# A change to a kernel

A Trainium2 kernel in Tile. Each change is traced through the code before it is run; then its result is given, and at the end why.

## The inputs

From the reference program:

~~~python
D_MODEL = 1024
BATCH = 1
SEQ = 256
DEPTH = 2
N_MIXERS = 2
N_LAYERS_A = (DEPTH + 1) // 2
N_LAYERS_B = DEPTH // 2
FOX_HEADS = 16
FOX_HEAD_DIM = D_MODEL // FOX_HEADS
Q_BLOCK = 128
FOX_IN = 4 * D_MODEL + FOX_HEADS
RET_HEADS = 4
RET_QK_DIM = D_MODEL // RET_HEADS
RET_V_DIM = 2 * D_MODEL // RET_HEADS
RET_CHUNK = 128
RET_IN = 2 * RET_HEADS * RET_QK_DIM + 2 * RET_HEADS * RET_V_DIM
N_GROUPS = 4
EXPERTS_PER_GROUP = 8
N_EXPERTS = N_GROUPS * EXPERTS_PER_GROUP
TOP_K = 2
EXPERT_FF = D_MODEL // 2
MOE_BLOCK = 128
EPS = 1e-6
NEG_INF = -1e30
ROPE_BASE = 10000.0
F32 = jnp.float32
CTX_LEN = 256
GRID_W = 64
MLSTM_HEADS = 4
MLSTM_HEAD_DIM = D_MODEL // 8
MLSTM_WIDTH = MLSTM_HEADS * MLSTM_HEAD_DIM
MLSTM_CHUNK = 128
FORGET_BIAS = 4.0
SGU_GROUPS = 4
SGU_WIDTH = D_MODEL // 4
SGU_CHUNK = 128
CONV_WIDTH = D_MODEL // 4
CONV_K = 31
MIX_WIDTH = MLSTM_WIDTH + SGU_WIDTH + CONV_WIDTH
FFN_HIDDEN = int(math.ceil(8 * D_MODEL / 3 / 256)) * 256
Q_OFF = 0
def setup_inputs(seed=0):
    out = dict(first_inputs(seed))
    for name, value in second_inputs(seed + 1).items():
        if name != "x":
            out[name + "_2"] = value
    return out
def setup_inputs(seed=0):
    import zlib
    import numpy as np
    out = dict(_drawn_inputs(seed))
    spreads = {}
    factors = {'ret_gn_gain': 4.829,
     'norm_mix': 3.15,
     'router_group_b': 5.827,
     'router_expert_b': 5.181,
     'norm1_g_2': 5.398,
     'mlstm_g_2': 39.253,
     'sgu_ln_g_2': 8.0,
     'sgu_ln_b_2': 8.0,
     'sgu_b_2': 8.0,
     'conv_b_2': 8.0,
     'conv_ln_g_2': 50.571,
     'conv_ln_b_2': 42.326,
     'norm2_g_2': 6.537,
     'final_g_2': 8.921}
    for name, (base, spread) in spreads.items():
        noise = np.random.default_rng([zlib.crc32(name.encode()), seed]).standard_normal(out[name].shape)
        drawn = base * np.exp(spread * noise) if base else spread * noise
        out[name] = __import__('jax').numpy.asarray(drawn.astype(out[name].dtype))
    for name, factor in factors.items():
        out[name] = (out[name] * factor).astype(out[name].dtype)
    return out
~~~

## The kernel

This version passes the check below. Parts that the changes do not touch are left out, as marked.

~~~python
import math
from contextlib import ExitStack, contextmanager
import numpy as np
import concourse.bass as bass
import concourse.tile as tile
from concourse import mybir
F32 = mybir.dt.float32
F32R = mybir.dt.float32r
I32 = mybir.dt.int32
U32 = mybir.dt.uint32
AF = mybir.ActivationFunctionType
ALU = mybir.AluOpType
AX = mybir.AxisListType
PSUM = bass.MemoryType.PSUM
D, T, P = 1024, 256, 128
EPS = 1e-6
# ... lines 17 to 53 left out
class Net:
    def __init__(self, tc, I, out, es, nw=6, dbg=None):
        self.tc, self.nc, self.I, self.out, self.es = tc, tc.nc, I, out, es
# ... lines 57 to 59 left out
        self.wp = pool("wp", nw)
        self.sm = pool("sm", 2)
# ... lines 62 to 68 left out
    def g(self):
        return self.pg.tile([P, 512], F32, tag="g", name="psg")
    def m(self):
        return self.pm.tile([P, 1024], F32, tag="m", name="psm")
    def two(self, mode):
        if mode == "f":
            return self.g(), self.g()
        t = self.m()
        return t[:, 0:512], t[:, 512:1024]
    def wload(self, src):
        rows, cols = src.shape
        w = self.wp.tile([P, 2048], F32, tag="w", name="w")
# ... lines 81 to 86 stand in the diff
        self.nc.sync.dma_start(v, src.rearrange("e p c -> p e c"))
        return v
    def copy(self, o, i, eng=None):
        if eng is None:
            self.flip ^= 1
            eng = "a" if self.flip else "v"
        if eng == "a":
            self.nc.scalar.copy(o, i)
        elif eng == "v":
            self.nc.vector.tensor_copy(o, i)
        else:
            self.nc.gpsimd.tensor_copy(o, i)
    def affine(self, o, i, scale, bias=None, eng=None):
        if eng is None:
            self.flip ^= 1
            eng = "a" if self.flip else "v"
        if eng == "a":
            self.nc.scalar.activation(o, i, AF.Identity, scale=scale, bias=0.0 if bias is None else bias)
        elif bias is None:
            self.nc.vector.tensor_scalar(o, i, scale, None, op0=ALU.mult)
        else:
            self.nc.vector.tensor_scalar(o, i, scale, bias, op0=ALU.mult, op1=ALU.add)
    def split(self, pool, tag, src, shape=None):
        nc = self.nc
        shape = shape or list(src.shape)
        h = pool.tile(shape, F32R, tag=tag + "h", name=tag + "h")
        l = pool.tile(shape, F32R, tag=tag + "l", name=tag + "l")
        nc.scalar.copy(h, src)
        eng = nc.gpsimd if tag == "w" and self.early > 0 else nc.vector
        self.early -= tag == "w"
        eng.tensor_tensor(l, src, h.bitcast(F32), op=ALU.subtract)
        return h, l
    def wparts(self, w, mode):
        k, c = w.shape[1], w.shape[2]
        if mode == "f":
            return ([w[:, j, :] for j in range(k)],)
        hs, ls = [], []
        kn = 1024 // c
        for k0 in range(0, k, kn):
            n = min(kn, k - k0)
            h, l = self.split(self.ws, "w", w[:, k0:k0 + n, :], [P, n, c])
            hs += [h[:, j, :] for j in range(n)]
            ls += [l[:, j, :] for j in range(n)]
        return hs, ls
# ... lines 131 to 147 stand in the diff
        nc, v = self.nc, self.nc.vector
        s2 = self.sm.tile([P, 2], F32, tag="s2", name="s2")
        for h in range(2):
            j, i = junk[:, b, h * 512:(h + 1) * 512], x[:, b, h * 512:(h + 1) * 512]
            if h == 0 or b == 0:
                nc.scalar.activation(j, i, AF.Square, accum_out=s2[:, h:h + 1])
            else:
                v.scalar_tensor_tensor(j, i, 1.0, i, op0=ALU.mult, op1=ALU.mult, accum_out=s2[:, h:h + 1])
        ss = self.sm.tile([P, 1], F32, tag="ss", name="ss")
        v.tensor_tensor(ss, s2[:, 0:1], s2[:, 1:2], op=ALU.add)
        return self.rstd(ss, D)
    def transposed(self, xn, b, cb):
        for kk in range(2):
            ps = self.g()
            for c in range(4):
                k = 4 * kk + c
                self.nc.tensor.transpose(ps[:, c * P:(c + 1) * P], xn[:, b, k * P:(k + 1) * P], self.ident)
# ... lines 165 to 171 stand in the diff
        if mode == "f" or shift is not None:
            t = pool.tile([P, 8, T], F32, tag=tag + "t", name="xt")
        if mode == "r":
            h = pool.tile([P, 8, T], F32R, tag=tag + "h", name="xh")
            l = pool.tile([P, 8, T], F32R, tag=tag + "l", name="xl")
        def put(k, ps, cols):
            for c in range(2):
                g, j = scale[:, k + c:k + c + 1], k + c
                if t is not None:
                    self.affine(t[:, j, cols], ps[:, c], g, shift[:, j:j + 1], "av"[c])
                else:
                    nc.scalar.activation(h[:, j, cols], ps[:, c], AF.Copy, scale=g)
                    v.scalar_tensor_tensor(l[:, j, cols], ps[:, c], g, h[:, j, cols].bitcast(F32),
                                           op0=ALU.mult, op1=ALU.subtract)
# ... lines 186 to 207 stand in the diff
        mm = [(a[:, k, :], x[:, k, :]) for k in range(8) for a, x in self.pairs(wp, xin)]
        for i, (a, x) in enumerate(mm):
            nc.tensor.matmul(ps[:16, :T], a, x, start=i == 0, stop=i == len(mm) - 1)
        gr = pool.tile([16, T], F32, tag="gr", name="gr")
        nc.scalar.activation(gr, ps[:16, :T], AF.Identity, bias=bias)
        ps = self.g()
        for b in range(2):
            nc.tensor.transpose(ps[:, b * 16:b * 16 + 16], gr[:, b * P:(b + 1) * P], self.ident[:16, :16])
        gc = pool.tile([P, 2, 16], F32, name="gc")
        nc.vector.tensor_copy(gc, ps[:, :32].rearrange("p (b c) -> p b c", b=2))
        return gc
    def fs(self, xin, wsrc, cb, mode):
        n = wsrc.shape[1]
        for n0 in range(0, n, 256):
# ... lines 222 to 224 left out
            for c in range(nn // P):
                o = ps[:, c * T:(c + 1) * T]
                mm = [(a[k][:, c * P:(c + 1) * P], x[:, k, :]) for k in range(8) for a, x in self.pairs(w, xin)]
# ... lines 228 to 232 left out
    def ts(self, xin, wsrc, cb, mode, nk=8, width=512):
        n = wsrc.shape[1]
        for n0 in range(0, n, width):
            ps = [self.g(), self.g()]
            step = 2048 // width
            for k0 in range(0, nk, step):
                kn = min(step, nk - k0)
                w = self.wparts(self.wload(wsrc[k0 * P:(k0 + kn) * P, n0:n0 + width]), mode)
                for b in range(2):
                    mm = [(x[:, k0 + k, b * P:(b + 1) * P], a[k]) for k in range(kn) for x, a in self.pairs(xin, w)]
# ... lines 243 to 250 left out
    def logsig(self, z, shape, tag):
        nc, v = self.nc, self.nc.vector
        t = lambda n: self.sm.tile(shape, F32, tag=tag + n, name=tag + n)
        e, u, w, c, o = t("e"), t("u"), t("w"), t("c"), t("o")
        v.scalar_tensor_tensor(e, z, -1.0, z, op0=ALU.mult, op1=ALU.max)
        nc.scalar.activation(e, e, AF.Exp, scale=-1.0)
# ... lines 257 to 264 left out
    def setup(self):
        nc, I, cp = self.nc, self.I, self.cp
# ... lines 267 to 272 left out
        self.x = cp.tile([P, 2, D], F32, name="x")
        for b in range(2):
            nc.sync.dma_start(self.x[:, b, :], I["x"][0, b * P:(b + 1) * P, :])
        r0 = self.wp.tile([P, 2048], F32, tag="w", name="rows0")[:16, :P]
# ... lines 277 to 284 left out
    def setup2(self):
        nc, I, cp = self.nc, self.I, self.cp
        rows = lambda a: a.rearrange("(r p) -> r p", p=P)
        r1 = self.wp.tile([P, 2048], F32, tag="w", name="rows1")[:80, :P]
        cols = cp.tile([P, 80], F32, name="cols")
        o = 0
        for n, src in [("norm_ffn", I["norm_ffn"]), ("norm1", I["norm1_g_2"]), ("norm2", I["norm2_g_2"]),
                       ("c", I["c_2"]), ("cc", I["c_ctx_2"]), ("gn", I["ret_gn_gain"])]:
            f = src.flatten() if len(src.shape) > 1 else src
            k = f.shape[0] // P
# ... lines 295 to 304 left out
        sg = self.sm.tile([P, 16], F32, name="sg16")
        nc.scalar.activation(sg, cols[:, 48:64], AF.Silu)
        nc.vector.tensor_copy(self.cc[:, :, 0:2], sg.rearrange("p (i k) -> p k i", i=2))
        self.ctx = cp.tile([P, 2, D], F32, name="ctx")
        nc.sync.dma_start(self.ctx, I["ctx_2"][0].rearrange("(b p) d -> p b d", p=P))
# ... lines 310 to 312 left out
    def setup_layer(self, l):
        nc, I, cp = self.nc, self.I, self.cp
        rows = lambda a: a.rearrange("(r p) -> r p", p=P)
        r = self.wp.tile([P, 2048], F32, tag="w", name="rows2")[:98, :P]
        b = I["b_in_2"][l]
        for n, (o, src) in enumerate([(0, b[0:2048]), (16, b[SGU_OFF:IN2]), (24, I["mlstm_g_2"][l]), (28, I["conv_b_2"][l]),
                                      (30, I["conv_ln_g_2"][l]), (32, I["conv_ln_b_2"][l])]):
            nc.sync.dma_start(r[o:o + src.shape[0] // P, :], rows(src))
# ... lines 321 to 332 left out
        self.l2[l] = dict(bq=c[:, 0:4], bk=ks, bo=c[:, 12:16], bu=c[:, 16:18], ba=c[:, 20:22], bg=c[:, 22:24],
                          mg=c[:, 24:28], cb=c[:, 28:30], cg=c[:, 30:32], cbb=c[:, 32:34],
                          cw=c[:, 34:96].rearrange("p (t c) -> p t c", c=2), gate_b=gb)
    def row_vectors(self, l, pool):
        nc, I, b = self.nc, self.I, self.I["b_in_2"][l]
        rb = pool.tile([P, 512 + 256 * 3 + 256], F32, name="rb")
        bc = lambda a, n: a.rearrange("(o n) -> o n", o=1).to_broadcast([n, a.shape[0]])
        nc.sync.dma_start(rb[:, 0:512], bc(b[1024:1536], P))
        nc.sync.dma_start(rb[:, 512:768], bc(b[SGU_OFF + 256:SGU_OFF + 512], P))
        nc.sync.dma_start(rb[:, 768:1024], bc(I["sgu_ln_g_2"][l], P))
        nc.sync.dma_start(rb[:, 1024:1280], bc(I["sgu_ln_b_2"][l], P))
        for g in range(4):
            nc.sync.dma_start(rb[g % 2 * 64:g % 2 * 64 + 64, 1280 + g // 2 * P:1280 + g // 2 * P + P],
                              bc(I["sgu_b_2"][l, g], 64))
        return dict(bv=rb[:, 0:512], sbv=rb[:, 512:768], lng=rb[:, 768:1024], lnb=rb[:, 1024:1280],
                    sb=rb[:, 1280:1536].rearrange("p (c q) -> p c q", c=2))
    def fox(self):
        nc, I, x = self.nc, self.I, self.x
        w_in, w_out = I["fox_w_in"][0], I["fox_w_out"][0]
        with ExitStack() as es:
# ... lines 353 to 358 left out
            xin = self.normed(fp, x, self.col("norm_mix", 0), None, "r")
# ... lines 360 to 362 left out
            def put(dst, scale):
                def cb(j, ps):
                    for s in range(2):
                        self.affine(dst[:64, 2 * j + s, :], ps[s * 64:(s + 1) * 64, :], scale)
                return cb
            yield from self.fs(xin, w_in[:, 0:1024], put(qa, 0.125), "r")
            z = self.sixteen(fp, xin, w_in[:, 4096:4112], bf, "r")
            lf = self.logsig(z, [P, 2, 16], "fl")
            kproj = self.fs(xin, w_in[:, 1024:2048], put(ka, 1.0), "r")
# ... lines 372 to 384 left out
            ct = f2.tile([16, 2, T], F32, tag="sc", name="ct", bufs=3)
# ... lines 386 to 390 left out
            va = fp.tile([P, 2, D], F32, name="va")
            vproj = self.ts(xin, w_in[:, 2048:3072], lambda b, n0, ps: self.copy(va[:, b, n0:n0 + 512], ps), "r")
# ... lines 393 to 395 left out
            ot = fp.tile([P, 8, T], F32, tag="xn", name="ot")
# ... lines 397 to 401 left out
            for _ in self.fs(xin, w_in[:, 3072:4096], lambda j, ps: self.copy(sg[:, j, :], ps), "r"):
# ... lines 403 to 417 left out
    def fox_heads(self, fp, f2, qa, ka, va, ot, masks):
        nc, v = self.nc, self.nc.vector
        parts = ((0, 128), (128, 384))
        def softmax(hp):
            ps = self.m()
            sc = f2.tile([P, 2, 384], F32, tag="sc", name="sc", bufs=3)
            mx = self.sm.tile([P, 4], F32, tag="fmx", name="fmx")
            su = self.sm.tile([P, 4], F32, tag="fsu", name="fsu")
            for s in range(2):
# ... lines 427 to 429 left out
                for i, (a, e) in enumerate(parts):
                    v.tensor_tensor_reduce(sc[:, s, a:e], o[:, a:e], masks[i], 1.0, NEG,
                                           op0=ALU.add, op1=ALU.max, accum_out=mx[:, 2 * s + i:2 * s + i + 1])
            v.tensor_scalar(mx, mx, -1.0, None, op0=ALU.mult)
            for s in range(2):
                for i, (a, e) in enumerate(parts):
                    j = 2 * s + i
                    self.last_exp = nc.scalar.activation(sc[:, s, a:e], sc[:, s, a:e], AF.Exp, bias=mx[:, j:j + 1],
                                                         accum_out=su[:, j:j + 1])
            v.reciprocal(su, su)
            for s in range(2):
                for i, (a, e) in enumerate(parts):
                    v.tensor_scalar(sc[:, s, a:e], sc[:, s, a:e], su[:, 2 * s + i:2 * s + i + 1], None, op0=ALU.mult)
            return sc
        def values(hp, sc):
            pt, pT = self.m(), f2.tile([P, 2, 384], F32, tag="pT", name="pT")
            po = self.g()
            for s in range(2):
                q = pt[:, s * 512:s * 512 + 384]
                for i in range(3):
                    nc.tensor.transpose(q[:, i * P:(i + 1) * P], sc[:, s, i * P:(i + 1) * P], self.ident)
# ... lines 451 to 456 left out
        held = []
# ... lines 458 to 463 left out
    def add_to(self, x):
        def cb(b, n0, ps):
            o = x[:, b, n0:n0 + ps.shape[1]]
            self.nc.vector.tensor_tensor(o, o, ps, op=ALU.add)
        return cb
    def choose(self, mp, L):
        nc, v = self.nc, self.nc.vector
        t = lambda n, *s, d=F32: mp.tile([P, 2] + list(s), d, name=n)
        grp = self.cst[:, C_GRP:C_GRP + 32]
        i8 = self.cst[:, C_I8:C_I8 + 8]
        def top(src, n):
            val, idx, f = t(n + "v", 8), t(n + "i", 8, d=U32), t(n + "f", 8)
            for b in range(2):
                v.max(out=val[:, b, :], in_=src[:, b, :])
            for b in range(2):
                v.max_index(out=idx[:, b, :], in_max=val[:, b, :], in_values=src[:, b, :])
            v.tensor_copy(f, idx)
            return val, f
        gv, gi = top(L[:, :, 0:8], "tg")
        sel, ein = t("sel", 32), t("ein", 8)
        for b in range(2):
            v.scalar_tensor_tensor(sel[:, b, :], grp, gi[:, b, 0:1], L[:, b, 8:40], op0=ALU.is_equal, op1=ALU.mult)
# ... lines 486 to 494 left out
    def spread(self, out, gi, w8):
        grp = self.cst[:, C_GRP:C_GRP + 32].rearrange("p (g i) -> p g i", g=4)
        for b in range(2):
            self.nc.vector.scalar_tensor_tensor(out[:, b, :].rearrange("p (g i) -> p g i", g=4), grp, gi[:, b, 0:1],
                                                w8[:, b:b + 1, :].to_broadcast([P, 4, 8]), op0=ALU.is_equal, op1=ALU.mult)
    def gates_of(self, mp, gv, gi, ev, ei):
        nc, v = self.nc, self.nc.vector
        t = lambda n, *s: mp.tile([P, 2] + list(s), F32, name=n)
        def softmax(val, n, name):
# ... lines 504 to 506 left out
            for b in range(2):
                nc.scalar.activation(p[:, b, :], val[:, b, 0:n], AF.Exp, bias=neg[:, b:b + 1], accum_out=s[:, b:b + 1])
            v.reciprocal(s, s)
            v.tensor_tensor(p, p, s.rearrange("p (b o) -> p b o", o=1).to_broadcast([P, 2, n]), op=ALU.mult)
# ... lines 511 to 516 left out
        v.tensor_tensor(g2, pe[:, :, 0:2], r.rearrange("p (b o) -> p b o", o=1).to_broadcast([P, 2, 2]), op=ALU.mult)
# ... lines 518 to 525 left out
    def moe(self, l):
        nc, I, x, v = self.nc, self.I, self.x, self.nc.vector
        w_gu, w_down = I["expert_w_gu"][l], I["expert_w_down"][l]
        with ExitStack() as es:
            pool = lambda n, b: es.enter_context(self.tc.tile_pool(name=n + str(l), bufs=b))
            mp, m2 = pool("mp", 1), pool("m2", 2)
            gain = self.col("norm_ffn", l)
# ... lines 533 to 536 left out
            v.tensor_tensor(wr, wr, gain.rearrange("p (k o) -> p k o", o=1).to_broadcast([P, 8, 40]), op=ALU.mult)
            br = mp.tile([P, 40], F32, name="br")
            nc.gpsimd.memset(br[:, 4:8], -3e38)
            nc.sync.dma_start(br[:, 0:4], I["router_group_b"][l:l + 1, :].to_broadcast([P, 4]))
            nc.sync.dma_start(br[:, 8:40], I["router_expert_b"][l:l + 1, :].to_broadcast([P, 32]))
# ... lines 542 to 544 left out
            xn = mp.tile([P, 2, D], F32, name="xn")
            rs = [self.rms(x, b, xn) for b in range(2)]
# ... lines 547 to 554 left out
            L = mp.tile([P, 2, 40], F32, name="L")
            for b in range(2):
                v.scalar_tensor_tensor(L[:, b, :], ps[:, b * 40:b * 40 + 40], rs[b], br, op0=ALU.mult, op1=ALU.add)
            for b in range(2):
                nc.scalar.activation(xn[:, b, :], x[:, b, :], AF.Copy, scale=rs[b])
            M, *top = self.choose(mp, L)
# ... lines 561 to 567 left out
            def places(e0, e1):
                n = e1 - e0
                for b in range(2):
                    v.tensor_tensor(oh[:, b, e0:e1], rk[:, b, e0:e1].rearrange("p (e o) -> p e o", o=1).to_broadcast([P, n, CAP]),
                                    self.cst[:, C_IOTA:C_IOTA + 32].rearrange("p (o s) -> p o s", o=1).to_broadcast([P, n, CAP]),
                                    op=ALU.is_equal)
            def gather(q):
                xg = m2.tile([P, 8, P], F32, tag="xg", name="xg")
                e0 = 4 * q
                for kk in range(2):
                    ps = self.g()
                    for c in range(4):
                        k = 4 * kk + c
                        for b in range(2):
                            nc.tensor.matmul(ps[:, c * P:(c + 1) * P], xn[:, b, k * P:(k + 1) * P],
                                             oh[:, b, e0:e0 + 4, :].rearrange("p e s -> p (e s)"), start=b == 0, stop=b == 1)
                    for c in range(4):
                        k = 4 * kk + c
                        self.affine(xg[:, k, :], ps[:, c * P:(c + 1) * P], gain[:, k:k + 1])
# ... lines 587 to 591 left out
            ps = self.g()
            nc.tensor.matmul(ps[:, 0:32], self.ones, M[:, 0, :], start=True, stop=False)
            nc.tensor.matmul(ps[:, 0:32], self.ones, M[:, 1, :], start=False, stop=True)
            cnt = mp.tile([P, 33], F32, name="cnt")
            v.tensor_copy(cnt[:, 0:32], ps[:, 0:32])
            v.tensor_reduce(cnt[:, 32:33], cnt[:, 0:32], axis=AX.X, op=ALU.max)
            cnti = mp.tile([P, 33], I32, name="cnti")
            v.tensor_copy(cnti, cnt)
            gov = mp.tile([P, 2, 32], F32, name="gov")
            v.scalar_tensor_tensor(gov, rk, float(CAP), G, op0=ALU.is_gt, op1=ALU.mult)
            self.tap("M%d" % l, M)
            self.tap("G%d" % l, G)
# ... lines 604 to 609 stand in the diff
                for b in range(2):
                    nc.gpsimd.tensor_tensor(og[:, b], oh[:, b, e0:e0 + 4, :],
                                            G[:, b, e0:e0 + 4].rearrange("p (e o) -> p e o", o=1).to_broadcast([P, 4, CAP]),
                                            op=ALU.mult)
                ps = self.g()
                for b in range(2):
                    nc.tensor.transpose(ps[:, b * P:b * P + P], og[:, b].rearrange("p e s -> p (e s)"), self.ident)
                sgt = m2.tile([P, T], F32, tag="sgt", name="sgt")
                self.copy(sgt, ps[:, 0:T])
                gu = self.m()
                for k in range(8):
                    ws = [self.wload2(w_gu[4 * q + 2 * j:4 * q + 2 * j + 2, k * P:(k + 1) * P, :]) for j in range(2)]
# ... lines 622 to 654 left out
            self.overflow(l, mp, m2, xn, gov, cnti, gain)
    def overflow(self, l, mp, m2, xn, gov, cnti, gain):
        nc, I, x, v, tc = self.nc, self.I, self.x, self.nc.vector, self.tc
        top = nc.values_load(cnti[0:1, 32:33], min_val=0, max_val=T)
        with tc.If(top > CAP):
            xT = mp.tile([P, 8, T], F32, tag="big", name="oxT")
            for b in range(2):
                self.transposed(xn, b, lambda k, ps: [self.affine(xT[:, k + c, b * P:(b + 1) * P], ps[:, c], gain[:, k + c:k + c + 1])
# ... lines 663 to 695 left out
    def retention(self):
        nc, I, x, v = self.nc, self.I, self.x, self.nc.vector
        w_in, w_out = I["ret_w_in"][0], I["ret_w_out"][0]
        with ExitStack() as es:
            pool = lambda n, b: es.enter_context(self.tc.tile_pool(name=n, bufs=b))
            self.ws = pool("rws", 3)
            rp, r2 = pool("rp", 1), pool("r2", 2)
            xin = self.normed(rp, x, self.col("norm_mix", 1), None, "r", tag="rx")
# ... lines 704 to 707 left out
            for dst, c0 in ((qr, 0), (kr, 1024)):
                hold = []
                def rot(j, ps):
# ... lines 711 to 714 left out
                    a = r2.tile([P, 2, T], F32, tag="ra", name="ra")
                    s = r2.tile([P, 2, T], F32, tag="rb", name="rb")
# ... lines 717 to 721 left out
                yield from self.fs(xin, w_in[:, c0:c0 + 1024], rot, "r")
            sc = []
            for h in range(4):
# ... lines 725 to 729 left out
                s = rp.tile([P, 384], F32, name="sc%d" % h)
                v.tensor_tensor(s, ps[:, :384], rt[:, 2 * T + h * 384:2 * T + h * 384 + 384], op=ALU.mult)
                sc.append(s)
            og = rp.tile([P, 2, 4, 512], F32, tag="xn", name="og")
            for h in range(4):
                vh = r2.tile([P, 2, 512], F32, tag="vh", name="vh")
                yield from self.ts(xin, w_in[:, 2048 + h * 512:2560 + h * 512], lambda b, n0, ps: self.copy(vh[:, b, :], ps), "r")
                for b in range(2):
                    ps = self.g()
                    if b == 0:
                        nc.tensor.matmul(ps, sc[h][:, 0:128], vh[:, 0, :], start=True, stop=True)
                    else:
                        nc.tensor.matmul(ps, sc[h][:, 128:256], vh[:, 0, :], start=True, stop=False)
                        nc.tensor.matmul(ps, sc[h][:, 256:384], vh[:, 1, :], start=False, stop=True)
                    mv = self.bn(ps)
                    rs = self.rstd(mv[:, 1:2], 1)
                    v.tensor_scalar(og[:, b, h, :], ps, mv[:, 0:1], rs, op0=ALU.subtract, op1=ALU.mult)
                def gate(b, n0, ps):
                    s = r2.tile([P, 512], F32, tag="sl", name="sl")
                    nc.scalar.activation(s, ps, AF.Silu)
                    nc.gpsimd.tensor_tensor(og[:, b, h, :], og[:, b, h, :], s, op=ALU.mult)
                yield from self.ts(xin, w_in[:, 4096 + h * 512:4608 + h * 512], gate, "r")
# ... lines 752 to 755 left out
            for j in range(8):
# ... lines 757 to 761 left out
                t = r2.tile([P, 2, T], F32, tag="ra", name="yt")
# ... lines 763 to 768 left out
            for n0 in range(0, D, 512):
# ... lines 770 to 780 left out
    def bn(self, src):
        st = self.sm.tile([P, 6], F32, tag="bns", name="bns")
        mv = self.sm.tile([P, 2], F32, tag="bnm", name="bnm")
        self.nc.vector.bn_stats(st, src)
        self.nc.vector.bn_aggr(mv, st)
        return mv
    def mods(self, l):
        nc, I, v = self.nc, self.I, self.nc.vector
        rows = [self.cp.tile([P, 512], F32, name="modr%d%d" % (l, n)) if n else
                self.wp.tile([P, 2048], F32, tag="w", name="modr")[:, :512] for n in range(3)]
# ... lines 791 to 812 left out
        sc = self.cp.tile([P, 2, 2, 8], F32, name="msc%d" % l)
        for w, (o, n) in enumerate(((8, "norm1"), (32, "norm2"))):
            for i in range(2):
                v.scalar_tensor_tensor(sc[:, w, i, :], mT[:, o:o + 8, i], 1.0, self.col(n, l), op0=ALU.add, op1=ALU.mult)
        sh = self.cp.tile([P, 2, 2, 8], F32, name="msh%d" % l)
        for w, o in enumerate((0, 24)):
            v.tensor_copy(sh[:, w], mT[:, o:o + 8, :].rearrange("p k i -> p i k"))
        self.l2[l]["sc"], self.l2[l]["sh"] = sc, sh
    def gate(self, l, w, i, pool):
        n, j0 = ((1, 0), (2, 2))[w]
        t = pool.tile([P, D], F32, tag="kt", name="gate")
        for h in range(2):
            r = 32 * (j0 + h) + i
            ps = self.g()
            self.nc.tensor.matmul(ps, self.ident[:, r:r + 1].to_broadcast([P, P]), self.l2[l]["mrow"][n],
# ... lines 828 to 839 stand in the diff
            yp = bp.tile([P, 4, 94] if grid else [P, 2, 286], F32, name="yp%d" % i)
            nc.gpsimd.memset(yp, 0.0)
            y1 = bp.tile([P, T], F32, tag="gr", name="y1") if grid else None
            ag = bp.tile([P, 2, T], F32, tag="ag", name="ag")
            yield from self.fs(xin, w_in[:, CONV_OFF + 256:CONV_OFF + 512], lambda j, ps: nc.scalar.activation(
                ag[:, j, :], ps, AF.Sigmoid, bias=L["bg"][:, j:j + 1]), mode)
            def glu(j, ps):
                r4 = lambda a: a.rearrange("p (r w) -> p r w", r=4)
                a, s = ps, ag[:, j, :]
                o = y1 if grid else yp[:, j, 15:271]
                if grid and j == 0:
                    o, a, s = yp[:, :, 15:79], r4(a), r4(s)
                v.scalar_tensor_tensor(o, a, L["ba"][:, j:j + 1], s, op0=ALU.add, op1=ALU.mult)
            pre = self.gates(bp, gc)
            yield
            yield from self.fs(xin, w_in[:, CONV_OFF:CONV_OFF + 256], glu, mode)
            acc = self.conv_taps(L, grid, bp, yp, y1)
# ... lines 857 to 862 stand in the diff
            kT[:, j, :], ps, 128.0 ** -0.5, L["bk"][:, j:j + 1], eng="a"), mode)
        va = bp.tile([P, 2, 4, 129], F32, name="va")
        nc.gpsimd.memset(va[:, :, :, 128:129], 1.0)
        yield from self.ts(xin, w_in[:, 1024:1536], lambda b, n0, ps: v.tensor_tensor(
            va[:, b, :, 0:128], ps.rearrange("p (h e) -> p h e", h=4), L["bv"].rearrange("p (h e) -> p h e", h=4), op=ALU.add), mode)
        kt = bp.tile([P, 2, 4, P], F32, name="kt")
        for b in range(2):
            ps = self.g()
            for h in range(4):
                nc.tensor.transpose(ps[:, h * P:(h + 1) * P], kT[:, h, b * P:(b + 1) * P], self.ident)
            self.copy(kt[:, b], ps.rearrange("p (h e) -> p h e", h=4))
        if full:
            yield from self.fs(xin, w_in[:, 0:512], lambda j, ps: self.affine(qT[:, j, :], ps, 1.0, L["bq"][:, j:j + 1], "a"), mode)
        yield from self.mlstm(l, i, mode, bp, b2, pre, qT, kT, kt, va, full)
        if not full:
            return
        uT = bp.tile([P, 2, T], F32, name="uT")
        yield from self.fs(xin, w_in[:, SGU_OFF:SGU_OFF + 256], lambda j, ps: nc.scalar.activation(
            uT[:, j, :], ps, AF.Gelu_apprx_tanh, bias=L["bu"][:, j:j + 1]), mode)
        yT = bp.tile([P, 8, T], F32, tag="xn", name="yT")
        conv = self.conv_norm(L, bp, acc, yT, mode)
        next(conv)
        vn = bp.tile([P, 2, 256], F32, name="vn")
        def sguv(b, n0, ps):
            v.tensor_tensor(vn[:, b, :], ps, L["sbv"], op=ALU.add)
            nc.scalar.activation(vn[:, b, :], vn[:, b, :], AF.Gelu_apprx_tanh)
            mv = self.bn(vn[:, b, :])
            rs = self.rstd(mv[:, 1:2], 1)
            v.tensor_scalar(vn[:, b, :], vn[:, b, :], mv[:, 0:1], rs, op0=ALU.subtract, op1=ALU.mult)
            nc.gpsimd.tensor_tensor(vn[:, b, :], vn[:, b, :], L["lng"], op=ALU.mult)
            nc.gpsimd.tensor_tensor(vn[:, b, :], vn[:, b, :], L["lnb"], op=ALU.add)
        yield from self.ts(xin, w_in[:, SGU_OFF + 256:SGU_OFF + 512], sguv, mode, width=256)
        next(conv, None)
        sO = bp.tile([P, 4, T], F32, name="sO")
        yield from self.fs(xin, w_in[:, 1536:2048], lambda j, ps: nc.scalar.activation(
            sO[:, j, :], ps, AF.Sigmoid, bias=L["bo"][:, j:j + 1]), mode)
        self.sgu(l, L, bp, vn, uT, yT, mode)
# ... lines 900 to 910 left out
        self.post(l, L, bp, sO, yT)
# ... lines 912 to 915 left out
        for hh in halves:
            ps = {h: [self.g(), self.g()] for h in hh}
            for k0 in (4, 0):
                for h in hh:
                    w = self.wparts(self.wload(w_out[k0 * P:(k0 + 4) * P, h * 512:(h + 1) * 512]), mode)
                    for b in range(2):
# ... lines 922 to 924 left out
                        if k0 == 0:
                            t = b2.tile([P, 512], F32, tag="w1", name="res")
# ... lines 927 to 930 left out
    def ffn(self, l, i, mode, bp, b2):
        nc, I, v, L = self.nc, self.I, self.nc.vector, self.l2[l]
        x = self.x if i == 0 else self.ctx
        xin = self.normed(bp, x, L["sc"][:, 1, i], L["sh"][:, 1, i], mode)
        w_gu, w_dn = I["w_gu_2"][l], I["w_down_2"][l]
        acc = [self.m(), self.m()] if mode == "r" else None
        nr = FFN // 256
        todo = None
        def down(r, hin):
            w = self.wparts(self.wload(w_dn[r * 256:(r + 1) * 256, :]), mode)
            for b in range(2):
                for half in range(2):
                    o = acc[b][:, half * 512:(half + 1) * 512] if acc else self.g()
                    mm = [(h[:, k, b * P:(b + 1) * P], a[k][:, half * 512:(half + 1) * 512])
                          for k in range(2) for h, a in self.pairs(hin, w)]
                    for n, (h, a) in enumerate(mm):
                        nc.tensor.matmul(o, h, a, start=(r == 0 or not acc) and n == 0,
                                         stop=(r == nr - 1 or not acc) and n == len(mm) - 1)
                    if not acc:
                        t = b2.tile([P, 512], F32, tag="w1", name="res")
                        xs = x[:, b, half * 512:(half + 1) * 512]
                        v.tensor_tensor(t, o, g2[:, half * 512:(half + 1) * 512], op=ALU.mult)
                        nc.gpsimd.tensor_tensor(xs, xs, t, op=ALU.add)
        for r in range(nr):
            h = b2.tile([P, 2, T], F32, tag="w0", name="ffh")
            yield from self.fs(xin, w_gu[:, r * 256:(r + 1) * 256],
                               lambda j, ps: nc.scalar.activation(h[:, j, :], ps, AF.Silu), mode)
            yield from self.fs(xin, w_gu[:, FFN + r * 256:FFN + (r + 1) * 256],
                               lambda j, ps: v.tensor_tensor(h[:, j, :], h[:, j, :], ps, op=ALU.mult), mode)
            if r == 0:
                g2 = self.gate(l, 1, i, bp)
            hin = self.split(b2, "ff", h) if mode == "r" else (h,)
            if todo:
                down(*todo)
                yield
            todo = (r, hin)
        down(*todo)
        yield
        if acc:
            for b in range(2):
                for half in range(2):
                    add = acc[b][:, half * 512:(half + 1) * 512]
                    t = b2.tile([P, 512], F32, tag="w1", name="res")
                    xs = x[:, b, half * 512:(half + 1) * 512]
                    v.tensor_tensor(t, add, g2[:, half * 512:(half + 1) * 512], op=ALU.mult)
                    v.tensor_tensor(xs, xs, t, op=ALU.add)
    def gates(self, bp, gc):
# ... lines 978 to 993 left out
        for d in range(2):
            for c in range(2):
                ps = self.g()
                for h in range(4):
                    nc.tensor.matmul(ps[:, h * P:(h + 1) * P], u[:, d, c, h:h + 1].to_broadcast([P, P]), self.ident,
                                     start=True, stop=True)
                j = bp.tile([P, P], F32, tag="mxj", name="mxj")
                for h in range(4):
                    v.tensor_tensor_reduce(j, ps[:, h * P:(h + 1) * P], (self.low, self.up)[d], 1.0, NEG,
                                           op0=ALU.add, op1=ALU.max, accum_out=mx[:, d, c, h:h + 1])
        return bc, u, mx
    def mlstm(self, l, i, mode, bp, b2, pre, qT, kT, kt, va, full):
        nc, v = self.nc, self.nc.vector
        bc, u, mx = pre
        L = self.l2[l]
        if i == 1:
            st = L["state"] = dict(m=self.cp.tile([P, 2, 4], F32, name="mst%d" % l),
# ... lines 1011 to 1013 left out
        else:
            st, zero = L["state"], False
        hs = None
        if full:
            hs = self.hs = bp.tile([P, 2, 4, P], F32, name="hs")
        for step in range(2):
            last = i == 0 and step == 1
# ... lines 1021 to 1026 left out
            if full:
                for d in range(2):
                    c = ch[d]
                    cols = slice(c * P, (c + 1) * P)
# ... lines 1031 to 1039 left out
                    for h in range(4):
                        nc.tensor.matmul(ps[:, h * P:(h + 1) * P], nr[:, h:h + 1].to_broadcast([P, P]), self.ident,
                                         start=True, stop=True)
                    E = b2.tile([P, 4, P], F32, tag="w0", name="E")
                    mask = (self.up, self.low)[d].rearrange("p (o q) -> p o q", o=1).to_broadcast([P, 4, P])
# ... lines 1045 to 1050 left out
                    num = b2.tile([P, 4, 129], F32, tag="w1", name="num")
                    if not zero:
                        pq = self.two(mode)
                        for hp in range(2):
# ... lines 1055 to 1058 left out
                            for s in range(2):
                                h = 2 * hp + s
                                nc.scalar.activation(num[:, h, :], ps[:, s * 129:(s + 1) * 129], AF.Copy, scale=wi[:, h:h + 1])
# ... lines 1062 to 1076 left out
                    dnb = dn.rearrange("p (h o) -> p h o", o=1).to_broadcast([P, 4, P])
# ... lines 1078 to 1083 left out
            if last:
                return
            ps = self.g()
            for d in range(2):
                r = (127, 0)[d]
                nc.tensor.matmul(ps[:, d * 8:d * 8 + 8], self.ident[:, r:r + 1].to_broadcast([P, P]),
# ... lines 1090 to 1103 left out
            for d in range(2):
                v.tensor_tensor(mn[:, d], lastc[:, d, 0], lastc[:, d, 1], op=ALU.add)
                ks = b2.tile([P, 4, P], F32, tag="w0", name="ks")
                v.tensor_tensor(ks, kt[:, ch[d]], kw[:, d].rearrange("p (h o) -> p h o", o=1).to_broadcast([P, 4, P]), op=ALU.mult)
# ... lines 1108 to 1119 left out
            st, zero = dict(m=mn, c=cn), False
            yield
    def sgu(self, l, L, bp, vn, uT, yT, mode):
# ... lines 1123 to 1131 left out
        for c in range(2):
# ... lines 1133 to 1139 left out
            v.tensor_tensor(o, ps[:, 0:256].rearrange("p (b q) -> p b q", b=2),
                            L["sb"][:, c:c + 1, :].to_broadcast([P, 2, P]), op=ALU.add)
            nc.gpsimd.tensor_tensor(yT[:, 4 + c, :], yT[:, 4 + c, :], uT[:, c, :], op=ALU.mult)
    def conv_taps(self, L, grid, bp, yp, y1):
        nc, v = self.nc, self.nc.vector
        cw, cb = L["cw"], L["cb"]
        acc = bp.tile([P, 2, T], F32, tag="ag", name="cacc")
        for c in range(2):
# ... lines 1148 to 1162 left out
            for t in range(n, 31):
                if t == n:
                    part = bp.tile(list(o.shape), F32, tag="cpa", name="cpart")
                    nc.scalar.activation(part, win(t), AF.Copy, scale=cw[:, t, c:c + 1])
                else:
                    tmp = bp.tile(list(o.shape), F32, tag="cpt", name="ctmp", bufs=2)
                    nc.scalar.activation(tmp, win(t), AF.Copy, scale=cw[:, t, c:c + 1])
# ... lines 1170 to 1173 left out
    def conv_norm(self, L, bp, acc, yT, mode):
# ... lines 1175 to 1177 left out
        for b in range(2):
# ... lines 1179 to 1182 left out
            rs = self.rstd(mv[:, 1:2], 1)
            v.tensor_scalar(n[:, b, :], ps[:, 0:256], mv[:, 0:1], rs, op0=ALU.subtract, op1=ALU.mult)
        yield
        pq = self.two(mode)
        for c in range(2):
# ... lines 1188 to 1190 left out
            nc.scalar.activation(yT[:, 6 + c, :], ps[:, 0:256], AF.Silu, scale=L["cg"][:, c:c + 1], bias=L["cbb"][:, c:c + 1])
    def post(self, l, L, bp, sO, yT):
        nc, v, hs = self.nc, self.nc.vector, self.hs
        ss = bp.tile([P, 8], F32, name="hss")
        for b in range(2):
            for h in range(4):
                j = bp.tile([P, P], F32, tag="mxj", name="hj")
                nc.scalar.activation(j, hs[:, b, h, :], AF.Square, accum_out=ss[:, b * 4 + h:b * 4 + h + 1])
        rs = self.rstd(ss, P)
        for b in range(2):
            v.tensor_tensor(hs[:, b], hs[:, b], rs[:, b * 4:b * 4 + 4].rearrange("p (h o) -> p h o", o=1).to_broadcast([P, 4, P]),
                            op=ALU.mult)
        for hp in range(2):
            ps = self.g()
            for s in range(2):
                for b in range(2):
                    nc.tensor.transpose(ps[:, s * 256 + b * P:s * 256 + b * P + P], hs[:, b, 2 * hp + s, :], self.ident)
            for s in range(2):
# ... lines 1209 to 1224 stand in the diff
            due += ratio
            while due >= 1.0:
                due -= 1.0
                next(side, None)
    def run(self):
        I = self.I
        def drain(*gens):
            for gen in gens:
                for _ in gen:
                    pass
        @contextmanager
# ... lines 1236 to 1245 left out
        drain(side)
        with pools("ca") as (bp, b2):
            side = self.mixer(0, 1, "f", bp, b2)
            self.weave(self.moe(0), side, 0.6)
            drain(side)
        def later():
            yield from self.setup_layer(1)
            yield from self.mods(1)
        side = later()
        self.weave(self.retention(), side, 0.6)
        drain(side)
        with pools("cb") as (bp, b2):
            def ctx():
                yield from self.ffn(0, 1, "f", bp, b2)
                yield from self.mixer(1, 1, "f", bp, b2, full=False)
# ... lines 1261 to 1271 stand in the diff
_INS = ["x", "fox_w_in", "fox_b_f", "fox_w_out", "ret_w_in", "ret_gn_gain", "ret_w_out", "norm_mix", "norm_ffn",
        "router_group_w", "router_group_b", "router_expert_w", "router_expert_b", "expert_w_gu", "expert_w_down",
        "norm_final", "c_2", "ctx_2", "c_ctx_2", "w_mod_2", "b_mod_2", "norm1_g_2", "w_in_2", "b_in_2", "mlstm_g_2",
        "sgu_ln_g_2", "sgu_ln_b_2", "sgu_w_2", "sgu_b_2", "conv_w_2", "conv_b_2", "conv_ln_g_2", "conv_ln_b_2",
        "w_out_2", "norm2_g_2", "w_gu_2", "w_down_2", "final_g_2"]
_OUTS = [((1, 256, 1024), "float32")]
def kernel(**inputs):
    import numpy as _np
    import concourse.bacc as _bacc
    import concourse.tile as _tile
    from concourse import mybir as _mybir
# ... lines 1283 to 1285 left out
    for name in _INS:
        a = _np.ascontiguousarray(inputs[name])
        arrays[f"in_{name}_dram"] = a
        args[name] = nc.dram_tensor(f"in_{name}_dram", a.shape, _mybir.dt.from_np(a.dtype), kind="ExternalInput").ap()
    a = constants()
    arrays["in_cst_dram"] = a
    args["cst"] = nc.dram_tensor("in_cst_dram", a.shape, _mybir.dt.from_np(a.dtype), kind="ExternalInput").ap()
    shape, dtype = _OUTS[0]
    out = nc.dram_tensor("out_0_dram", shape, _mybir.dt.from_np(_np.dtype(dtype)), kind="ExternalOutput").ap()
# ... lines 1295 to 1298 left out
~~~

## The check

Each version is built for the chip and then run in the instruction-level simulator with its race detector on. The run must end, and the outputs must be finite and agree with the reference within bounds. A version can fail by a data race, a semaphore race, a deadlock, NaN or inf, wrong values, a read of memory that it has not written, or a refusal by the build. The simulator fills memory that was never written with NaN and refuses most reads of bytes that still belong to an earlier tile. Tile gives a tile its slot at its first write; tiles of one tag take their slots in the order in which the code first writes them, while other ready work may be reordered; a deadlock over slots is found when the kernel is built.

## Change 1, to the kernel above

~~~diff
--- before.py
+++ after.py
@@ -81,6 +81,11 @@
         v = w[:, :rows // P * cols].rearrange("p (k c) -> p k c", c=cols)
         self.nc.sync.dma_start(v, src.rearrange("(k p) c -> p k c", p=P))
         return v
+    def wtile(self):
+        return self.wp.tile([P, 2048], F32, tag="w", name="w").rearrange("p (b d) -> p b d", b=2)
+    def gain(self, src, g):
+        self.nc.sync.dma_start(g, src.rearrange("(o d) -> o d", o=1).to_broadcast([P, D]))
+        return g
     def wload2(self, src):
         w = self.wp.tile([P, 2048], F32, tag="w", name="w")
         v = w.rearrange("p (e c) -> p e c", e=2)
@@ -131,17 +136,20 @@
     def pairs(self, a, b):
         return [(a[0], b[0])] if len(a) == 1 else [(a[0], b[0]), (a[1], b[0]), (a[0], b[1])]
     def rstd(self, ss, n, eps=EPS):
-        v, shape = self.nc.vector, list(ss.shape)
-        t = lambda k, d=F32: self.sm.tile(shape, d, tag="rs%s%d" % (k, ss.free_size()), name="rs")
-        h, f, y, q = t("h"), t("f"), t("y", I32), t("q")
-        v.tensor_scalar(h, ss, 1.0 / n, eps, op0=ALU.mult, op1=ALU.add)
+        h = self.sm.tile(list(ss.shape), F32, tag="rsh%d" % ss.free_size(), name="rsh")
+        self.nc.vector.tensor_scalar(h, ss, 1.0 / n, eps, op0=ALU.mult, op1=ALU.add)
+        return self.rsqrt(h)
+    def rsqrt(self, h):
+        v, shape = self.nc.vector, list(h.shape)
+        t = lambda k, d=F32: self.sm.tile(shape, d, tag="rs%s%d" % (k, h.free_size()), name="rs")
+        f, y, q, g = t("f"), t("y", I32), t("q"), t("g")
         v.tensor_copy(f, h.bitcast(I32))
         v.tensor_scalar(y, f, -0.5, float(0x5f3759df), op0=ALU.mult, op1=ALU.add)
-        v.tensor_scalar(h, h, -0.5, None, op0=ALU.mult)
+        v.tensor_scalar(g, h, -0.5, None, op0=ALU.mult)
         y = y.bitcast(F32)
         for _ in range(3):
             v.tensor_tensor(q, y, y, op=ALU.mult)
-            v.tensor_tensor(q, q, h, op=ALU.mult)
+            v.tensor_tensor(q, q, g, op=ALU.mult)
             v.scalar_tensor_tensor(y, q, 1.5, y, op0=ALU.add, op1=ALU.mult)
         return y
     def rms(self, x, b, junk):
@@ -165,7 +173,22 @@
             q = ps.rearrange("p (c t) -> p c t", c=4)
             cb(4 * kk, q[:, 0:2])
             cb(4 * kk + 2, q[:, 2:4])
-    def normed(self, pool, x, scale, shift, mode, tag="x"):
+    def twice(self, x, b, y, g, junk):
+        nc, v = self.nc, self.nc.vector
+        s = self.sm.tile([P, 2, 2], F32, tag="s4", name="s4")
+        for i in range(2):
+            c = slice(i * 512, (i + 1) * 512)
+            (v if b else nc.gpsimd).tensor_tensor(y[:, b, c], x[:, b, c], g[:, c], op=ALU.mult)
+            nc.scalar.activation(junk[:, b, c], x[:, b, c], AF.Square, accum_out=s[:, 0, i:i + 1])
+            v.scalar_tensor_tensor(junk[:, b, c], y[:, b, c], 1.0, y[:, b, c], op0=ALU.mult, op1=ALU.mult,
+                                   accum_out=s[:, 1, i:i + 1])
+        h = self.sm.tile([P, 2], F32, tag="twh", name="twh")
+        v.tensor_tensor(h, s[:, :, 0], s[:, :, 1], op=ALU.add)
+        v.tensor_scalar(h, h, 1.0 / D, None, op0=ALU.mult)
+        v.tensor_scalar(h[:, 0:1], h[:, 0:1], EPS, None, op0=ALU.add)
+        v.scalar_tensor_tensor(h[:, 1:2], h[:, 0:1], EPS, h[:, 1:2], op0=ALU.mult, op1=ALU.add)
+        return self.rsqrt(h)
+    def normed(self, pool, x, scale, shift, mode, tag="x", first=None):
         nc, v = self.nc, self.nc.vector
         xn = pool.tile([P, 2, D], F32, tag="xn", name="xn")
         t = h = l = None
@@ -186,22 +209,30 @@
             if t is not None and h is not None:
                 nc.scalar.copy(h[:, k:k + 2, cols], t[:, k:k + 2, cols])
                 v.tensor_tensor(l[:, k:k + 2, cols], t[:, k:k + 2, cols], h[:, k:k + 2, cols].bitcast(F32), op=ALU.subtract)
+        if first is not None:
+            junk = self.wtile()
         for b in range(2):
-            rs = self.rms(x, b, xn)
+            if first is None:
+                rs, src = self.rms(x, b, xn), x
+            else:
+                r2 = self.twice(x, b, xn, first, junk)
+                rs, src = r2[:, 1:2], xn
             for i in range(2):
-                o, q = (a[:, b, i * 512:(i + 1) * 512] for a in (xn, x))
+                o, q = (a[:, b, i * 512:(i + 1) * 512] for a in (xn, src))
                 if i:
                     nc.scalar.activation(o, q, AF.Copy, scale=rs)
                 else:
                     v.tensor_scalar(o, q, rs, None, op0=ALU.mult)
             self.transposed(xn, b, lambda k, ps: put(k, ps, slice(b * P, (b + 1) * P)))
+            if first is not None:
+                v.scalar_tensor_tensor(x[:, b, :], x[:, b, :], r2[:, 0:1], first, op0=ALU.mult, op1=ALU.mult)
         if mode == "r":
             self.early = 3
             return h, l
         return (t,)
     def sixteen(self, pool, xin, wsrc, bias, mode):
         nc = self.nc
-        w = pool.tile([P, 8, 16], F32, name="w16")
+        w = self.wp.tile([P, 2048], F32, tag="w", name="w16")[:, :P].rearrange("p (k c) -> p k c", k=8)
         nc.sync.dma_start(w, wsrc.rearrange("(k p) c -> p k c", p=P))
         wp = (w,) if mode == "f" else self.split(pool, "w16", w)
         ps = self.g()
@@ -604,6 +635,9 @@
             yield
             for q in range(8):
                 e0 = 4 * q
+                if q == 7 and l == 1:
+                    assert self.ctx_done
+                    self.fgain = self.gain(I["norm_final"], self.ctx[:, 0, :])
                 if q:
                     xg = gather(q)
                 og = m2.tile([P, 2, 4, CAP], F32, tag="og", name="og")
@@ -828,12 +862,13 @@
                                   start=True, stop=True)
             self.copy(t[:, h * 512:(h + 1) * 512], ps)
         return t
-    def mixer(self, l, i, mode, bp, b2, full=True):
+    def mixer(self, l, i, mode, bp, b2, full=True, first=None):
         nc, I, v, L = self.nc, self.I, self.nc.vector, self.l2[l]
-        L = dict(L, **self.row_vectors(l, bp))
         x = self.x if i == 0 else self.ctx
         w_in = I["w_in_2"][l]
-        xin = self.normed(bp, x, L["sc"][:, 0, i], L["sh"][:, 0, i], mode)
+        xin = self.normed(bp, x, L["sc"][:, 0, i], L["sh"][:, 0, i], mode, first=first)
+        if not full:
+            self.ctx_done = True
         gc = self.sixteen(bp, xin, w_in[:, GATE_OFF:GATE_OFF + 16], L["gate_b"], mode)
         grid = i == 0
         if full:
@@ -857,6 +892,7 @@
         else:
             pre = self.gates(bp, gc)
             yield
+        L = dict(L, **self.row_vectors(l, bp))
         qk = bp.tile([P, 8, T], F32, tag="xt" if mode == "r" else "qk", name="qk")
         qT, kT = qk[:, 0:4, :], qk[:, 4:8, :]
         yield from self.fs(xin, w_in[:, 512:1024], lambda j, ps: self.affine(
@@ -1209,16 +1245,21 @@
                 h = 2 * hp + s
                 v.scalar_tensor_tensor(yT[:, h, :], ps[:, s * 256:(s + 1) * 256], L["mg"][:, h:h + 1], sO[:, h, :],
                                        op0=ALU.mult, op1=ALU.mult)
-    def final_norm(self, gain, last):
+    def last_norm(self):
         nc, v, x = self.nc, self.nc.vector, self.x
-        g = self.wp.tile([P, 2048], F32, tag="w", name="fg")[:, :D]
-        nc.sync.dma_start(g, gain.rearrange("(o d) -> o d", o=1).to_broadcast([P, D]))
-        junk = self.wp.tile([P, 2048], F32, tag="w", name="sq").rearrange("p (b d) -> p b d", b=2)
+        g, junk, y = self.gain(self.I["final_g_2"], self.wtile()[:, 0, :]), self.wtile(), self.wtile()
         for b in range(2):
             rs = self.rms(x, b, junk)
-            v.scalar_tensor_tensor(x[:, b, :], x[:, b, :], rs, g, op0=ALU.mult, op1=ALU.mult)
-            if last:
-                nc.sync.dma_start(self.out[0, b * P:(b + 1) * P, :], x[:, b, :])
+            for i in range(2):
+                c = slice(i * 512, (i + 1) * 512)
+                (v if i else nc.gpsimd).tensor_tensor(y[:, b, c], x[:, b, c], g[:, c], op=ALU.mult)
+            for i in range(2):
+                c = slice(i * 512, (i + 1) * 512)
+                if i:
+                    nc.scalar.activation(y[:, b, c], y[:, b, c], AF.Copy, scale=rs)
+                else:
+                    v.tensor_scalar(y[:, b, c], y[:, b, c], rs, None, op0=ALU.mult)
+                nc.sync.dma_start(self.out[0, b * P:(b + 1) * P, c], y[:, b, c])
     def weave(self, main, side, ratio):
         due = 0.0
         for _ in main:
@@ -1261,11 +1302,10 @@
             side = ctx()
             self.weave(self.moe(1), side, 1.0)
             drain(side)
-        self.final_norm(I["norm_final"], False)
         for l in range(2):
             with pools("x%d" % l) as (bp, b2), self.tc.tile_pool(name="ws%d" % l, bufs=3) as self.ws:
-                drain(self.mixer(l, 0, "r", bp, b2), self.ffn(l, 0, "r", bp, b2))
-        self.final_norm(I["final_g_2"], True)
+                drain(self.mixer(l, 0, "r", bp, b2, first=None if l else self.fgain), self.ffn(l, 0, "r", bp, b2))
+        self.last_norm()
 def build(tc, I, out):
     with ExitStack() as es:
         Net(tc, I, out, es).run()
~~~

### Trace

1. Hunks in order.
- Adds `wtile` (a tag "w" tile of `self.wp`, viewed [P, 2, 1024]) and `gain` (a broadcast DMA into a given view).
- Splits `rstd` into `rstd` and `rsqrt`. Tags are rsh, rsf, rsy, rsq and a new rsg, each suffixed by free size.
- Adds `twice`, with sm tags "s4" and "twh". `normed` takes `first`.
- Moves `w16` from the caller's pool to a tag "w" slot.
- In `moe`, at q == 7 and l == 1, asserts `ctx_done` and loads norm_final into `self.ctx[:, 0, :]`.
- In `mixer`, moves `row_vectors` later, passes `first`, and sets `ctx_done`.
- Replaces `final_norm` by `last_norm`. `run` drops the first final norm and folds it into the l = 0 mixer.

2. Does `rsqrt` keep the old arithmetic? The old code overwrote h with -0.5h; the new one writes `g` and leaves h. `f` takes the integer value of h's bits, `y` gets -0.5f + 0x5f3759df converted to int32, then three rounds use q = y·y·g and y = (q + 1.5)·y. This is the same Newton step. Every tile is written before it is read: f by `tensor_copy`, y by `tensor_scalar`, g by `tensor_scalar`, q by the first `tensor_tensor`. For [P,1] the tags are rsh1, rsf1, rsy1, rsq1 and rsg1, all distinct.

3. Is the algebra in `twice` right? Let m = mean x², y = x·g and e = EPS. The old path is x1 = y·(m+e)^-½, then x1·(mean x1² + e)^-½. Multiplying through, the combined factor on y is (mean y² + e(m+e))^-½. The code sets h0 = m + e in the `h[:, 0:1]` line, then h1 = h0·EPS + mean y². The order matters: the add to h0 comes before the h1 line, and both are Vector instructions whose dependency through `h` Tile tracks. `rsqrt(h)` then gives r2[:, 0] = (m+e)^-½ and r2[:, 1] = the combined factor. In `normed`, `rs, src = r2[:, 1:2], xn` scales y, and x becomes x·r2[:, 0]·first afterwards. That matches both consumers: the projection input and the residual.

4. Do the indices of `s` agree? s is [P, 2, 2], with the quantity in the middle and the half last. For i = 0, `s[:, 0, 0:1]` gets the x² half and `s[:, 1, 0:1]` the y² half; i = 1 fills column 1. `s[:, :, 0]` plus `s[:, :, 1]` gives [P, 2], so all four elements are written. The accumulating `scalar_tensor_tensor` has the form already in `rms`.

5. Hazards inside `twice`: the Square activation writes `junk[:, b, c]`, then Vector writes the same bytes. Nothing uses the junk values, and the write-after-write is tracked by Tile. For b = 0 the product y runs on GpSimd, all SBUF operands, and Vector then reads y as a tracked dependency. For b = 1 Vector does both. No operand is in PSUM. The GpSimd page's warning about cores running ahead concerns cross-partition reads; these are partition-local.

6. Is r2 kept long enough? With sm at 2 buffers, b = 0 takes rsy2 slot 0, and its last reader is the x update at the end of that trip. b = 1 takes slot 1. No other printed call has free size 2 while this runs: the l = 0 "r" mixer is drained alone. The x update of half b touches only `x[:, b, :]`, so b = 1 still reads unnormalised x. `transposed` reads xn only.

7. Can the "w" slots deadlock? In `normed`, junk is first written in `twice` b = 0 and last used in `twice` b = 1; between them no other tag "w" tile is written, since `normed` does not yield. `w16` is written and consumed inside `sixteen`, also with no yield; its matmuls depend on xin, written earlier. `last_norm` holds three tiles (g, junk, y), against nw = 6 by default. Does `split` treat it differently? The tag passed is "w16", so `self.early` is unchanged. The [:, :128] view rearranged with k = 8 gives [P, 8, 16], exactly the DMA's extent, so no unwritten byte is read.

8. Is `self.ctx[:, 0, :]` free at the load? The remaining reader in program order is `normed` of mixer(1, 1, full=False), which reads rms inputs and scaled copies; afterwards that mixer returns at `if not full: return`, before any residual. The DMA into ctx waits on those reads through Tile's tracking. Later, mixer(l, 0) and ffn(l, 0) use `self.x`. So the gain survives until `first` is read.

9. Does the assert hold during tracing? `ctx_done` is set on entry to mixer(1, 1), after ffn(0, 1). FFN is 2816, so nr = 11. If `fs` yields once per 256 columns, ffn yields 11·2 + 10 + 1 = 33 times, and the 34th `next` sets the flag. At ratio 1.0 that needs 34 yields of `moe(1)` before q = 7. The yields inside the q loop lie in lines 622–654, left out, and `fs`'s own yield in 228–232. One per k would give 7·8 = 56 plus the earlier one, ample; fewer than five per q would miss. The printed lines neither confirm nor refute it, so this stays an open build-time condition.

10. Does moving `row_vectors` leave an early reader? Its keys are bv, sbv, lng, lnb and sb. Printed uses before the new place are sc, sh, gate_b, bg, ba, and `conv_taps` with cw and cb, all in `self.l2[l]`. bv is first read by the va projection, after the move; sbv, lng, lnb and sb follow. The closures capture L by name, and the rebound dict holds the old keys too.

11. `last_norm`: y[:, b, c] is written by GpSimd for half 0 and Vector for half 1, scaled in place by Vector and Scalar, then DMAed. Each pair b, i covers 512 columns, so all 256×1024 outputs are written. x·g·rs equals the old x·rs·g up to rounding. The x rows need no update, as nothing follows.

12. Space: w16 leaves the fox and mixer pools (512 bytes each); a few padded [P,1] to [P,8] sm tags come in. The growth is small and the total cannot be formed.

13. Weighing: arithmetic, tags, slot order and operand placement all close. The riskiest new access is the gain DMA over `self.ctx[:, 0, :]`, closed by `if not full: return` and by `assert self.ctx_done`, itself dependent on unprinted yield counts. Should anything fail, that assertion stopping the build would come first. The forecast is a pass.

Verdict before the run: it passes the check (chance of passing: 87 in 100).

### Result

The version passed the check.

## Why change 1 passed

A near version deadlocked:

~~~text
DeadlockException: Deadlock detected!
Tile w_10116 (needed by I-10049, BassTileConditionalBlock from kernel.py::693) is waiting for a slot of tag 'w' (without tag= or offset=, a tile's tag is its name) of pool 'wp' (bufs=6); only 1 of that tag's slots is held (by w_9826), but this control-flow block can't start until as many are free as its body uses.
If the tiles on a line above must be live at the same time, raise bufs= for their tag or give some of them another tag.
  line 1333, in kernel: with _tile.TileContext(nc) as tc:
~~~

From that version to this one:

~~~diff
--- before.py
+++ after.py
@@ -84,6 +84,5 @@
     def wtile(self):
         return self.wp.tile([P, 2048], F32, tag="w", name="w").rearrange("p (b d) -> p b d", b=2)
-    def gain(self, src):
-        g = self.wtile()[:, 0, :]
+    def gain(self, src, g):
         self.nc.sync.dma_start(g, src.rearrange("(o d) -> o d", o=1).to_broadcast([P, D]))
         return g
@@ -638,5 +637,6 @@
                 e0 = 4 * q
                 if q == 7 and l == 1:
-                    self.fgain = self.gain(I["norm_final"])
+                    assert self.ctx_done
+                    self.fgain = self.gain(I["norm_final"], self.ctx[:, 0, :])
                 if q:
                     xg = gather(q)
@@ -868,4 +868,6 @@
         w_in = I["w_in_2"][l]
         xin = self.normed(bp, x, L["sc"][:, 0, i], L["sh"][:, 0, i], mode, first=first)
+        if not full:
+            self.ctx_done = True
         gc = self.sixteen(bp, xin, w_in[:, GATE_OFF:GATE_OFF + 16], L["gate_b"], mode)
         grid = i == 0
@@ -1246,5 +1248,5 @@
     def last_norm(self):
         nc, v, x = self.nc, self.nc.vector, self.x
-        g, junk, y = self.gain(self.I["final_g_2"]), self.wtile(), self.wtile()
+        g, junk, y = self.gain(self.I["final_g_2"], self.wtile()[:, 0, :]), self.wtile(), self.wtile()
         for b in range(2):
             rs = self.rms(x, b, junk)
~~~

The change needs the `norm_final` gain from `q == 7` of `moe(1)` until the l = 0 mixer reads `first`. Between the two stands `self.overflow(...)`, whose body is `with tc.If(top > CAP)`.

In the near version `gain` took its buffer with `self.wtile()`, a tag "w" slot of `wp`. That tile stayed live across the block. The message states the rule: a control-flow block cannot start until as many slots are free as its body uses. It names pool `wp` (bufs=6) with only one slot held, by w_9826, so the body evidently needs all six. The message does not name the holder's source line, but the gain tile is the only tag "w" tile that the repair takes away, and without it the build passes, so the holder is the gain tile. Its release waited on the mixer, which comes after the block, so the cycle could not open.

Here `self.gain(I["norm_final"], self.ctx[:, 0, :])` writes into the persistent `ctx` tile, and no "w" slot spans the block. That reuse is sound only once the context is finished. `if not full: self.ctx_done = True` follows the last `normed` read of `self.ctx`, and `assert self.ctx_done` checks it during the build. The old kernel was protected because its `final_norm` took `g` only after `moe(1)`, past the block.

On a chip. No chip run of this version is shown, and a pass in the simulator leaves that open.

The trace in hindsight. The forecast was right. Step 8 decided most of it: it showed that `ctx` is free at the load and that the gain survives until `first` is read. The slot check in step 7 covered `junk`, `w16` and the three tiles of `last_norm`, but never set the "w" tag against the `tc.If` block of `overflow`, which is where the near version died. Step 9 rested on left-out yields; its count of 33 holds (11·2 + 10 + 1, with one yield per `fs` call), and the pass settles that `assert self.ctx_done` held. Step 12 formed no space total; the build found room.

To carry over. When a change keeps a pooled tile live from before a `tc.If` to after it, count the tag's slots that the block's body needs against those left free, and where a finished buffer is reused instead, find its last reader.
